# A change to a kernel

A Trainium2 kernel in Tile. Each change is traced through the code before it is run; then its result is given, and at the end why.

## The inputs

From the reference program:

~~~python
D_MODEL = 1024
BATCH = 1
SEQ = 128
DEPTH = 2
DEC_BATCH = 1
DEC_SEQ = 512
PAST_LEN = 128
GRID_W = 64
N_AH_LAYERS = (DEPTH + 1) // 2
N_ML_LAYERS = DEPTH // 2
A_HEADS = 4
A_KV_HEADS = 2
A_GROUP = A_HEADS // A_KV_HEADS
A_HEAD_DIM = 128
A_Q = A_HEADS * A_HEAD_DIM
A_KV = A_KV_HEADS * A_HEAD_DIM
Q_BLOCK = 128
ROPE_THETA = 10000.0
HY_CH = D_MODEL // 2
HY_BANDS = 8
HY_EMB = 1 + 2 * HY_BANDS
HY_W = 64
HY_TARGET = 1e-2
HY_FAST_PCT = 0.3
HY_SLOW_PCT = 1.5
HY_MAX_DECAY = math.log(HY_TARGET) / HY_FAST_PCT
HY_MIN_DECAY = math.log(HY_TARGET) / HY_SLOW_PCT
AH_IN = A_Q + 2 * A_KV + 3 * HY_CH
AH_OUT = A_Q + HY_CH
ML_HEADS = 8
ML_HEAD_DIM = D_MODEL // ML_HEADS
ML_W = ML_HEADS * ML_HEAD_DIM
ML_IN = 4 * ML_W + 4 * ML_HEADS
ML_CHUNK = 64
D_FF = 2816
NORM_EPS = 1e-6
NEG_BIG = -1e30
kernel_name = 'hybrid_diffusion_step'
~~~

The reference program's inputs, by name, type and shape:

~~~text
x_prompt: float32 [1, 128, 1024]
x_sample: float32 [1, 512, 1024]
cache_attn_k: float32 [1, 1, 128, 2, 128]
cache_attn_v: float32 [1, 1, 128, 2, 128]
state_mlstm_C: float32 [1, 1, 2, 8, 128, 128]
state_mlstm_n: float32 [1, 1, 2, 8, 128]
state_mlstm_m: float32 [1, 1, 2, 8]
c: float32 [1, 1024]
c_ctx: float32 [1024]
w_mod: float32 [2, 1024, 6144]
b_mod: float32 [2, 6144]
norm_mix_pre: float32 [2, 1024]
norm_mix_post: float32 [2, 1024]
norm_ffn_pre: float32 [2, 1024]
norm_ffn_post: float32 [2, 1024]
ffn_w_up: float32 [2, 1024, 5632]
ffn_conv_w: float32 [2, 3, 5632]
ffn_conv_b: float32 [2, 5632]
ffn_w_down: float32 [2, 2816, 1024]
ah_w_in: float32 [1, 1024, 2560]
ah_w_out: float32 [1, 1024, 1024]
attn_q_norm: float32 [1, 128]
attn_k_norm: float32 [1, 128]
hy_conv_w: float32 [1, 3, 1536]
hy_conv_b: float32 [1, 1536]
hy_w1: float32 [1, 17, 64]
hy_b1: float32 [1, 64]
hy_w2: float32 [1, 64, 64]
hy_b2: float32 [1, 64]
hy_w3: float32 [1, 64, 1024]
hy_b3: float32 [1, 1024]
hy_sin_freq: float32 [1, 2, 64]
hy_skip: float32 [1, 512]
ml_w_in: float32 [1, 1024, 4128]
ml_b_gates: float32 [1, 32]
ml_conv_w: float32 [1, 3, 2048]
ml_conv_b: float32 [1, 2048]
ml_head_norm: float32 [1, 1024]
ml_w_out: float32 [1, 1024, 1024]
~~~

## The kernel

This version passes the check below. Parts that the changes do not touch are left out, as marked.

~~~python
import math
from contextlib import ExitStack
import numpy as np
import concourse.bass as bass
import concourse.tile as tile
from concourse import mybir
from concourse._compat import with_exitstack
F32 = mybir.dt.float32
FR = mybir.dt.float32r
I32 = mybir.dt.int32
BF = mybir.dt.bfloat16
AF = mybir.ActivationFunctionType
ALU = mybir.AluOpType
AX = mybir.AxisListType
P = 128
D = 1024
KT = D // P
LS, LP = 512, 128
T = LS + LP
NTT = T // P
FF = 2816
NJ = FF // P
CUT = 384
HALVES = ((0, 1, 2), (3, 4))
EPS = 1e-6
DH = 128
NH = 4
NMH = 8
HC = 512
HE = 17
HW = 64
NEG = -1e30
MAGIC = 12582912.0
RSQ = 0x5F3759DF
VEC = {}
_n = 0
for _name, _w in (
    ("g_mix0", 8), ("g_ffn0", 8), ("g_mix1", 8), ("g_ffn1", 8),
    ("fw0", 132), ("fb0", 44), ("fw1", 132), ("fb1", 44),
    ("hw", 36), ("hb", 12), ("hskip", 4),
    ("mw", 48), ("mb", 16), ("mnorm", 8), ("gb", 1), ("m0", 1),
    ("c", 16), ("hf0", 1), ("hb1", 1), ("hf1", 1), ("hb2", 1),
    ("idst", 40), ("comb", 4), ("bm0", 48), ("bm1", 48),
):
    VEC[_name] = (_n, _n + _w)
    _n += _w
NV = _n
def bc(ap, shape):
    return ap.broadcast_to(list(shape))
class Order:
    LAT = 125.0
    TICK = 10240.0 / 3
    WARM = 1275.0
    LEAD = 2500.0
    SPARE = 7000.0
    def __init__(self):
        self.t = dict.fromkeys(("PE", "DVE", "ACT", "POOL", "SP"), 0.0)
        self.wrote = {}
        self.last = {}
        self.sides = []
        self.ready = set()
        self.cap = {"mm": 3, "aux": 2}
        self.slots = {k: [0.0] * n for k, n in self.cap.items()}
        self.fin = 0.0
        self.ticks = {}
        self.after = None
        self.dma = 0.0
        self.idle = lambda: False
    @property
    def clock(self):
        return self.t["PE"]
    @staticmethod
    def blocks(ap):
        d = ap.ap
        pitch = d[0][0] or 1
        lo = hi = ap.offset % pitch if pitch > 1 else 0
        for st, n in d[1:]:
            if st > 0:
                hi += st * (n - 1)
            else:
                lo += st * (n - 1)
        return ap.name, range(lo // P, hi // P + 1)
    def avail(self, aps):
        t = 0.0
        for ap in aps:
            nm, bl = self.blocks(ap)
            w = self.wrote.get(nm)
            if w:
                t = max([t] + [w[q] for q in bl if q in w])
        return t
    def issue(self, eng, cost, outs, ins, lat=0.0, rows=1.0):
        t = max(self.t[eng], self.avail(ins) + self.LAT)
        for o in outs + [i for i in ins if str(i.space) == bass.MemoryType.PSUM]:
            x = self.last.get(o.name)
            if x is not None and x[1] != eng:
                t = max(t, x[0] + self.LAT)
        if eng == "PE":
            q = int(t // self.TICK)
            self.ticks[q] = self.ticks.get(q, 0.0) + cost * rows
            if self.ticks.get(q - 1, 0.0) < self.WARM:
                cost *= 2
        e = t + cost
        self.t[eng] = e
        f = e + lat
        for o in outs:
            nm, bl = self.blocks(o)
            w = self.wrote.setdefault(nm, {})
            for q in bl:
                w[q] = f
        for o in list(outs) + list(ins):
            x = self.last.get(o.name)
            if x is None or x[0] < f:
                self.last[o.name] = (f, eng)
        self.fin = max(self.fin, f)
    def side_after(self, *aps):
        self.after = self.avail(aps)
    def side_free(self, ap):
        self.after = self.last[ap.name][0]
    def spawn(self, gen, after=(), low=0.0, lead=None):
        self.sides.append([max(self.clock, self.avail(after)), gen, (), low, self.LEAD if lead is None else lead])
    def when(self, s):
        r = s[2]
        if s[3] and not r:
            return max(s[0], self.t["DVE"] - s[3], self.t["ACT"] - s[3])
        t = max(s[0], self.t["DVE"] - s[4], self.t["ACT"] - s[4])
        if isinstance(r, str):
            return max(t, min(self.slots[r])) if self.slots[r] else None
        return t if all(k in self.ready for k in r) else None
    def step(self, s):
        keep, self.fin = self.fin, 0.0
        s[2] = ()
        try:
            d = next(s[1])
        except StopIteration:
            self.sides = [x for x in self.sides if x is not s]
            self.fin = keep
            return
        s[0] = max(self.fin, s[0])
        if self.after is not None:
            s[0], self.after = max(self.clock, self.after), None
        if isinstance(d, (list, str)):
            s[2] = d
        elif d is not None:
            s[0] = self.clock + d
        self.fin = keep
    def pump(self):
        while True:
            for s in self.sides:
                w = self.when(s)
                if w is not None and w <= self.clock:
                    self.step(s)
                    break
            else:
                if max(self.t["DVE"], self.t["ACT"]) > self.clock + self.SPARE or not self.idle():
                    return
    def first(self):
        return min(((w, n) for n, w in enumerate(map(self.when, self.sides)) if w is not None), default=(None, 0))
    def advance(self):
        w, n = self.first()
        assert w is not None, [(x[1].__name__, x[2]) for x in self.sides]
        self.step(self.sides[n])
    def until(self, t):
        self.pump()
        while True:
            w, n = self.first()
            if w is None or w >= max(t, self.clock):
                return
            self.step(self.sides[n])
    def need(self, keys):
        for k in keys:
            while k not in self.ready:
                self.advance()
    def drain(self):
        while self.sides:
            self.advance()
    def take(self, kind):
        while not self.slots[kind]:
            self.advance()
        self.until(min(self.slots[kind]))
    def got(self, kind, ap):
        assert self.slots[kind], ap.name
        t = min(self.slots[kind])
        self.slots[kind].remove(t)
        self.last[ap.name] = (t, "")
    def gave(self, kind, ap):
        self.slots[kind].append(self.last[ap.name][0])
class Lane:
    def __init__(self, od, engine, key):
        self.od, self.engine, self.key = od, engine, key
    def cost(self, op, outs, ins):
        n = 1
        for d in max(outs + ins, key=lambda a: a.free_size()).shape[1:]:
            n *= d
        psum = any(str(a.space) == bass.MemoryType.PSUM for a in outs + ins)
        if self.key == "DVE":
            if op in ("tensor_scalar", "tensor_copy") and not psum:
                return 0.52 * n + 70 + (60 if len(ins) > 1 else 0)
            return 1.04 * n + (130 if psum else 70)
        if self.key == "ACT":
            return 0.833 * n + 95 + (145 if len(ins) > 1 else 0)
        if op == "tensor_tensor":
            return 2.3 * n + 25
        return 1.05 * n + 25
    def __getattr__(self, op):
        f = getattr(self.engine, op)
        def call(*args, **kw):
# ... lines 207 to 211 left out
            if op == "dma_start":
                t = self.od.t
                n = outs[0].nbytes()
                self.od.issue("SP", 70.0, [], [])
                self.od.dma = max(self.od.dma, self.od.t["SP"], self.od.avail(ins)) + n / 400.0
                f_ = self.od.dma + 2000.0
                for o in outs:
                    nm, bl = self.od.blocks(o)
                    w = self.od.wrote.setdefault(nm, {})
                    for q in bl:
                        w[q] = f_
                self.od.fin = max(self.od.fin, f_)
                return r
            self.od.issue(self.key, self.cost(op, outs, ins), outs, ins)
            return r
        self.__dict__[op] = call
        return call
class Task:
    def __init__(self, run, src=None, prep=None, hold=False, keys=()):
        self.run, self.src, self.prep, self.hold, self.keys = run, src, prep, hold, keys
        self.w = None
class Bunch:
    def __init__(self, nc, od):
        self.tensor = nc.tensor
        self.vector, self.scalar = Lane(od, nc.vector, "DVE"), Lane(od, nc.scalar, "ACT")
        self.gpsimd, self.sync = Lane(od, nc.gpsimd, "POOL"), Lane(od, nc.sync, "SP")
@with_exitstack
def hybrid_step(ctx: ExitStack, tc: tile.TileContext, A: dict, O: dict):
    od = Order()
    nc = Bunch(tc.nc, od)
    ctx.enter_context(tc.manual_schedule())
    cst = ctx.enter_context(tc.tile_pool(name="cst", bufs=1))
    wp = ctx.enter_context(tc.tile_pool(name="wp", bufs=3))
    rw = ctx.enter_context(tc.tile_pool(name="rw", bufs=3))
    mw = ctx.enter_context(tc.tile_pool(name="mw", bufs=2))
    rp = ctx.enter_context(tc.tile_pool(name="rp", bufs=11))
    pp = ctx.enter_context(tc.tile_pool(name="pp", bufs=44))
    sp = ctx.enter_context(tc.tile_pool(name="sp", bufs=24))
    mmp = ctx.enter_context(tc.tile_pool(name="mmp", bufs=3, space=bass.MemoryType.PSUM))
    auxp = ctx.enter_context(tc.tile_pool(name="auxp", bufs=2, space=bass.MemoryType.PSUM))
    def const(shape, name, src=None, dt=F32):
        t = cst.tile(shape, dt, tag=name, name=name)
        if src is not None:
            nc.sync.dma_start(t, src)
        return t
    def page(name, dt=F32):
        return pp.tile([P, 648], dt, tag="pg", name=name)
    def row(name, dt=F32):
        return rp.tile([P, D], dt, tag="row", name=name)
    def small(name, n, dt=F32):
        return sp.tile([P, 8], dt, tag="sm", name=name)[:, :n]
    def mm(name):
        t = mmp.tile([P, 1024], F32, tag="mm", name=name)
        od.got("mm", t)
        return t
    def aux(name):
        t = auxp.tile([P, 512], F32, tag="aux", name=name)
        od.got("aux", t)
        return t
    def MM(out, lhsT, rhs, start=True, stop=True):
        r = nc.tensor.matmul(out, lhsT, rhs, start=start, stop=stop)
        n = 1
        for d in rhs.shape[1:]:
            n *= d
        t = max(107.0, n / 2.4 + 2.5)
        t = t if rhs.dtype == FR else max(214.0, 4 * n / 2.4 + 5.0)
        od.issue("PE", t, [out], [lhsT, rhs], 100.0, lhsT.shape[0] / P)
    def TR(out, in_, idn=None):
        r = nc.tensor.transpose(out, in_, ident if idn is None else idn)
        od.issue("PE", 107.0, [out], [in_], 100.0)
    vec = const([P, NV], "vec", A["vec"])
    ident = const([P, P], "ident", A["ident"])
    ones = const([P, P], "ones")
    nc.vector.memset(ones, 1.0)
    onesr = const([P, P], "onesr", dt=FR)
    nc.scalar.copy(onesr, ones)
    def V(name, i=0, n=1, p0=0, p1=P):
        o = VEC[name][0]
        return vec[p0:p1, o + i : o + i + n]
    def split(h, l, src, eng=None, copy=nc.scalar.copy):
        copy(h, src)
        (eng or nc.vector).tensor_tensor(l, src, h.bitcast(F32), op=ALU.subtract)
    def rsqrt(ss, n, scale, name, eps=EPS):
        v, y, q, a = (small(name + c, n) for c in "vyqa")
        nc.vector.tensor_scalar(v, ss, scale, eps, op0=ALU.mult, op1=ALU.add)
        nc.vector.tensor_scalar(y.bitcast(I32), v.bitcast(I32), -0.5, RSQ, op0=ALU.mult, op1=ALU.add)
        nc.vector.scalar_tensor_tensor(q, v, -0.5, y, op0=ALU.mult, op1=ALU.mult)
        for n in range(3):
            nc.vector.tensor_tensor(a, q, y, op=ALU.mult)
            if n < 2:
                nc.vector.scalar_tensor_tensor(q, a, 1.5, q, op0=ALU.add, op1=ALU.mult)
            nc.vector.scalar_tensor_tensor(y, a, 1.5, y, op0=ALU.add, op1=ALU.mult)
        return y
    SPLIT3 = ((0, 0), (1, 0), (0, 1))
    def mm3(out, lhs, rhs, first=True, last=True):
        for q, (a, b) in enumerate(SPLIT3):
            MM(out, lhs[a], rhs[b], first and q == 0, last and q == 2)
    def fm_part(out, w, act, c0, c1):
        for k in range(KT):
            if k % 2 == 0:
                od.until(od.avail([x[:, k * P : (k + 2) * P] for x in w] + [x[:, c0:c1] for x in act[k] + act[k + 1]]))
            mm3(out, [x[:, k * P : (k + 1) * P] for x in w], [x[:, c0:c1] for x in act[k]], k == 0, k == KT - 1)
            if k % 2:
                yield
    def fm_task(src, act, name, evac, needs=()):
        def run(w):
            od.need(needs)
            od.take("mm")
            ps = mm(name)
            yield from fm_part(ps[:, P:512], w, act, 0, CUT)
            yield from fm_part(ps[:, 512 : 512 + T - CUT], w, act, CUT, T)
            evac([(ps[:, P : P + T], 0, T)])
            od.gave("mm", ps)
        return Task(run, src)
    def fm_head(specs, act, needs_a, needs_b):
# ... lines 327 to 329 left out
        def early(n):
            def run(w):
                od.need(needs_a)
                if n % 2 == 0:
                    od.take("mm")
                    st[n] = mm(specs[n][1])
                    left[n] = min(2, n_ - n)
                st[n, "w"] = w
                o = n % 2 * 512
                yield from fm_part(st[n - n % 2][:, o : o + CUT], w, act, 0, CUT)
            return Task(run, specs[n][0], hold=n >= n_ - 3)
        def late(n):
            def run(w):
                od.need(needs_b)
                od.take("aux")
                pl = aux(specs[n][1] + "l")
                held = w is None
                yield from fm_part(pl[:, 0 : T - CUT], st[n, "w"] if held else w, act, CUT, T)
                m, o = n - n % 2, n % 2 * 512
                specs[n][2]([(st[m][:, o : o + CUT], 0, CUT), (pl[:, 0 : T - CUT], CUT, T)])
                od.gave("aux", pl)
                left[m] -= 1
                if not left[m]:
                    od.gave("mm", st[m])
                if held:
                    release()
            return Task(run, None if n >= n_ - 3 else specs[n][0])
        back = list(range(max(0, n_ - 3), n_)) + list(range(max(0, n_ - 3)))
        return [early(n) for n in range(n_)] + [late(n) for n in back]
    def fm_first(specs, act):
        st = []
        def take(n):
            def run(w):
                st.append(w)
                yield
            return Task(run, specs[n][0], hold=True)
        def all_(_):
            ps = []
            for n in range(3):
                od.take("mm")
                ps.append(mm(specs[n][1]))
            for k in range(KT):
                od.need([("k", k)])
                for n in range(3):
                    for o, c0, c1 in ((P, 0, CUT), (512, CUT, T)):
                        od.until(od.avail([x[:, k * P : (k + 1) * P] for x in st[n]] + [x[:, c0:c1] for x in act[k]]))
                        mm3(ps[n][:, o : o + c1 - c0], [x[:, k * P : (k + 1) * P] for x in st[n]],
                            [x[:, c0:c1] for x in act[k]], k == 0, k == KT - 1)
                    if k == KT - 1:
                        specs[n][2]([(ps[n][:, P : P + T], 0, T)])
                        od.gave("mm", ps[n])
                        release()
                    yield
        return [take(n) for n in range(3)] + [Task(all_)]
    def tm_tasks(lhs, src, nk, groups, name, finish, prep=None, needs=lambda k, g: (), single=False):
        out, held = [], {}
        def group(g, order):
            tiles, pss = groups[g], {}
            last = g == len(groups) - 1
            keep = KEEPL if last else KEEP
            def step(n, i):
                k = order[n]
                w, a = held[k], lhs(k, i, g)
                od.until(od.avail(list(w) + list(a)))
                for q, (x, y) in enumerate(SPLIT3):
                    for c in range(2):
                        s = slice(c * 512, c * 512 + 512)
                        MM(pss[i][:, s], a[x], w[y][:, s], n == 0 and q == 0, n == nk - 1 and q == 2)
            def make(n):
                k = order[n]
                old = g > 0 and n < KEEP
                def run(w):
                    od.need(needs(k, g))
                    if not old:
                        held[k] = w
                    if n == nk - 1 and not last and prep is not None:
                        for m in range(nk - 1, nk - 1 - KEEP, -1):
                            prep(order[m], g + 1)
                    if nk - keep <= n < nk - 1:
                        yield
                        return
                    for i in tiles:
                        if n == 0:
                            od.take("mm")
                            pss[i] = mm(f"{name}{g}_{i}")
                        for m in range(nk - keep, nk) if n == nk - 1 else (n,):
                            step(m, i)
                            if last and n == nk - 1 and i == tiles[-1]:
                                release()
                            yield
                        if n == nk - 1 and single:
                            finish(pss[i], i)
                    if n == nk - 1 and not single:
                        finish(dict(pss), tiles)
                    if old:
                        release()
                return Task(run, None if old else src(k), prep=None if prep is None or old else (lambda: prep(k, g)),
                            keys=needs(k, g), hold=n >= nk - keep)
            return [make(n) for n in range(nk)]
        order = list(range(nk))
        for g in range(len(groups)):
            out.append(group(g, order))
            order = order[: -KEEP - 1 : -1] + order[: nk - KEEP]
        return out
    KEEP = 3
    KEEPL = 2
# ... lines 436 to 438 left out
        for ps, c0, c1 in parts:
            nc.scalar.activation(z[:, c0:c1], ps, AF.Identity, bias=V(bname, m), scale=w(1))
        for ps, c0, c1 in parts:
# ... lines 442 to 452 left out
    mods = {}
    def mod_shift(l, s, pt, bias):
        m = const([P, KT, 2], f"mod_{l}{s}")
        pt3 = pt[:, 0:16].rearrange("p (k s) -> p k s", s=2)
        if bias:
            nc.vector.tensor_tensor(m, pt3, bc(V(f"bm{l}", 8 * s, 8).unsqueeze(2), [P, KT, 2]), op=ALU.add)
        src = m if bias else pt3
        if s in (1, 4):
            g = V(("g_mix" if s == 1 else "g_ffn") + str(l), 0, 8).unsqueeze(2)
            nc.vector.scalar_tensor_tensor(m, src, 1.0, bc(g, [P, KT, 2]), op0=ALU.add, op1=ALU.mult)
        elif not bias:
            nc.vector.tensor_copy(m, pt3)
        od.gave("aux", pt)
        mods[l, s] = m
        od.ready.add(("mod", l, s))
# ... lines 468 to 471 left out
    def early_load(n):
        while len(early["tiles"]) < min(n, len(early["blocks"])):
            q = len(early["tiles"])
            pool, tag = (mw, "mw") if q >= 6 else (wp, "wl" if q % 2 else "wh")
            t = pool.tile([P, 1024], F32, tag=tag, name=f"we{q}")
            nc.sync.dma_start(t.rearrange("p (j c) -> p j c", j=2), early["blocks"][q])
            early["tiles"].append(t)
    def mod_early(l, s, whole):
        st = {}
        nr = 2 if whole else 4
        def load_bias():
            st["r"] = row(f"modr{l}{s}")
            nc.sync.dma_start(st["r"][nr : nr + 1, :], A["b_mod"][l : l + 1, s * D : (s + 1) * D])
        early["bias"].append(load_bias)
        def finish():
            r = st["r"]
            yield
            yield "aux"
            pt = aux(f"modt{l}{s}")
            for k in range(KT):
                MM(pt[:, 2 * k : 2 * k + 2], r[0 : nr + 1, k * P : (k + 1) * P], V("comb", nr - 2, 2, 0, nr + 1))
            mod_shift(l, s, pt, False)
        def make(n, k):
            src = A["w_mod"][l, k * 256 : (k + 1) * 256, s * D + n * 512 : s * D + n * 512 + 512]
            src = src.rearrange("(j p) c -> p j c", p=P)
            if whole:
                q = len(early["blocks"])
                early["blocks"].append(src)
            def run(w):
                if k == 0:
                    od.take("aux")
                    st["acc"] = aux(f"mod{l}{s}{n}")
                acc = st["acc"]
                parts, c = ([early["tiles"][q]], sc) if whole else (w, scr)
                od.until(od.avail(parts))
                for j in range(2):
                    for m, x in enumerate(parts):
                        o = nr * (2 * k + j)
                        MM(acc[0:nr, :], c[:, o : o + nr], x[:, j * 512 : j * 512 + 512],
                           k == 0 and j == 0 and m == 0, k == 3 and j == 1 and m == len(parts) - 1)
                if whole and q in (1, 3, 5):
                    release()
                if k == 3:
                    nc.scalar.copy(st["r"][0:nr, n * 512 : n * 512 + 512], acc[0:nr, :])
                    od.gave("aux", acc)
                    if n == 1:
                        od.spawn(finish())
                yield
            return Task(run, None if whole else src)
        return [make(n, k) for n in range(2) for k in range(4)]
    def mod_section(l, s):
        def finish():
            yield
            if s not in (2, 5):
                yield "aux"
                pt = aux(f"modt{l}{s}")
                for k in range(KT):
                    for g in range(2):
                        MM(pt[:, 2 * k + g : 2 * k + g + 1], acc[g][:, k * P : (k + 1) * P], ones[:, 0:1])
                mod_shift(l, s, pt, True)
                return
            for g in range(2):
                t = row(f"gate{l}{s}{g}")
                h = mw.tile([P, D], FR, tag="mw", name=f"moda{l}{s}{g}")
                low = mw.tile([P, D], FR, tag="mw", name=f"modb{l}{s}{g}")
                split(h, low, acc[g])
                od.side_after(low)
                for n in range(2):
                    c = slice(n * 512, n * 512 + 512)
                    yield "aux"
                    pb = aux(f"modp{l}{s}{g}{n}")
                    MM(pb, onesr, h[:, c], True, False)
                    MM(pb, onesr, low[:, c], False, True)
                    nc.vector.tensor_tensor(t[:, c], pb, gain[:, c], op=ALU.mult)
                    od.gave("aux", pb)
                mods[l, s, g] = t
            od.ready.add(("mod", l, s))
        def load(k):
            w = mw.tile([P, D], F32, tag="mw", name=f"mw{l}{s}{k}")
            nc.sync.dma_start(w, A["w_mod"][l, k * P : (k + 1) * P, s * D : (s + 1) * D])
            return w
        w = [load(0)]
        acc = [row(f"acc{l}{s}{g}") for g in range(2)]
# ... lines 555 to 560 left out
            src = A["post_mix" if s == 2 else "post_ffn"][l : l + 1, :]
            nc.sync.dma_start(gain, src.broadcast_to([P, D]))
        for k in range(KT):
            if k + 1 < KT:
                if k:
                    od.side_free(w[k - 1])
                    yield
                w.append(load(k + 1))
            od.side_after(w[k])
            yield
            if k == 1 and s in (2, 5):
                for g, eng in enumerate((nc.vector, nc.gpsimd)):
                    for n in range(2):
                        r = acc[g][0:1, n * 512 : n * 512 + 512]
                        eng.tensor_tensor(r, r, bias[n][0:1, 0:512], op=ALU.add)
            c = sc[:, 2 * k : 2 * k + 2]
            if k == 0:
                nc.vector.tensor_scalar(acc[0], w[k], c[:, 0:1], None, op0=ALU.mult)
                nc.scalar.mul(acc[1], w[k], c[:, 1:2])
            else:
                nc.vector.scalar_tensor_tensor(acc[0], w[k], c[:, 0:1], acc[0], op0=ALU.mult, op1=ALU.add)
                nc.scalar.mul(w[k], w[k], c[:, 1:2])
                nc.gpsimd.tensor_tensor(acc[1], acc[1], w[k], op=ALU.add)
        od.side_after(*acc)
        yield
        yield from finish()
    def mod_chain(sections, keys):
        yield list(keys)
        for l, s in sections:
            yield from mod_section(l, s)
    SLACK0 = 6000.0
    SLACK1 = 2500.0
    SLACK2 = 500.0
    SLACK3 = 250.0
    SLACK4 = 1000.0
    def spawn_mods(slack, *sections, keys=()):
        def run(_):
            od.spawn(mod_chain(sections, keys), low=slack)
            yield
        return Task(run)
    def new_act(name):
        return [(page(f"{name}h{k}", FR), page(f"{name}l{k}", FR)) for k in range(KT)]
    def pre_norm(xs, tiles, l, s, act, name, key, xn):
        n = len(tiles)
        ss = small(name + "ss", n)
# ... lines 606 to 619 left out
        for i in tiles:
# ... lines 621 to 645 left out
            od.ready.add((key, l, i))
    def first_norm(xs, xT, tiles, junk):
        ss = small(f"x{tiles[0]}ss", len(tiles))
        for j, i in enumerate(tiles):
# ... lines 650 to 668 left out
    def first_mod(xT, act):
# ... lines 670 to 672 left out
        for k in range(KT):
            y = xT[k]
            nc.vector.tensor_scalar(y[:, 0:LS], y[:, 0:LS], gs[:, k, 0:1], sh[:, k, 0:1], op0=ALU.mult, op1=ALU.add)
            nc.scalar.activation(y[:, LS:T], y[:, LS:T], AF.Identity, bias=sh[:, k, 1:2], scale=gs[:, k, 1:2])
            split(act[k][0][:, 0:T], act[k][1][:, 0:T], y[:, 0:T], nc.gpsimd if k % 3 == 2 else nc.vector)
            od.ready.add(("k", k))
            yield 0
        for i in range(NTT):
            od.ready.add(("am", 0, i))
    ROWS = 4
    def boundary(pss, tiles, l, s, xs, nxt, name, key):
        n = len(tiles)
        ss = small(name + "ss", n)
        t = {}
        yield [("mod", l, s)]
        junk = page(name + "j").bitcast(BF)[:, 0:D]
        for j, i in enumerate(tiles):
            if nxt is not None and i >= ROWS:
                yield [(key, l + (s == 5), i - ROWS)]
            t[i] = row(f"{name}t{i}")
            nc.scalar.activation(junk, pss[i], AF.Square, accum_out=ss[:, j : j + 1])
            nc.vector.tensor_tensor(t[i], pss[i], mods[l, s, 0 if i < 4 else 1], op=ALU.mult)
            od.gave("mm", pss[i])
            yield 0
        od.side_after(ss)
        yield
        r = rsqrt(ss, n, 1.0 / D, name)
        for j, i in enumerate(tiles):
            nc.vector.scalar_tensor_tensor(xs[i], t[i], r[:, j : j + 1], xs[i], op0=ALU.mult, op1=ALU.add)
            yield 0
            if nxt is None:
                nc.sync.dma_start(O["y"][i * P : (i + 1) * P, :], xs[i])
        if nxt is None:
            return
        yield from pre_norm(xs, tiles, l + (s == 5), 3 if s == 2 else 0, nxt, name + "n", key, t)
# ... lines 708 to 711 left out
    PIB = float(np.nextafter(np.float32(np.pi), np.float32(0)))
    def sin_arg(ps, fname, bname, name):
        x = page(name + "x")[:HW, :T]
        k = page(name + "k")[:HW, :T]
        nc.vector.tensor_scalar(x, ps, V(bname, 0, 1, 0, HW), V(fname, 0, 1, 0, HW), op0=ALU.add, op1=ALU.mult)
        nc.vector.tensor_scalar(k, x, 1.0 / pi2, MAGIC, op0=ALU.mult, op1=ALU.add)
        nc.vector.tensor_scalar(k, k, MAGIC, None, op0=ALU.subtract)
        for cc in (C1, C2, C3):
            nc.vector.scalar_tensor_tensor(x, k, -cc, x, op0=ALU.mult, op1=ALU.add)
        nc.vector.tensor_scalar(x, x, PIB, -PIB, op0=ALU.min, op1=ALU.max)
        return x
    def block(b):
        if b == 4:
            return slice(LS, T)
        t0 = (b // 2) + 2 * P * (b % 2)
        return slice(t0, t0 + 2 * P - 1, 2)
# ... lines 728 to 776 left out
        ps = mm(f"hyf{b}")
# ... lines 778 to 791 left out
    def load_win(b):
        if b < 5:
            hy["win"][b] = page(f"win{b}")
            nc.sync.dma_start(hy["win"][b][:, 0:HC], A["hy_win"][b])
    G = []
    def filter_spectrum(ft):
# ... lines 798 to 804 left out
        ps = mm("gpp")
# ... lines 806 to 809 left out
        od.ready.add("G")
    def inline(gen):
        def run(_):
            for r in gen:
                if isinstance(r, str):
                    od.take(r)
                elif isinstance(r, list):
                    od.need(r)
                yield
        return Task(run)
# ... lines 820 to 836 left out
    def load_idft():
        hy["dfi"] = row("dfi")
        nc.sync.dma_start(hy["dfi"], A["idft_s"])
        nc.sync.dma_start(hy["dfp"][:, 256:512], A["idft_p"])
    def inverse(i, ab, yp):
        cl = (i % 2) * P
        ps = aux(f"iy{i}")
# ... lines 844 to 855 left out
        ps = aux(f"iz{i}")
# ... lines 857 to 863 left out
    def long_conv(hf):
# ... lines 865 to 872 left out
        ps = aux(f"vpp{hf}")
# ... lines 874 to 886 left out
        for ft in range(2):
            C, S = page(f"vc{ft}{hf}")[:, 0:512], page(f"vs{ft}{hf}")[:, 0:512]
# ... lines 889 to 910 left out
    def hy_out(i, z):
        yield [("y", i)]
        nc.gpsimd.tensor_tensor(vx[i][:, 0:T], z[:, 0:T], vx[i][:, 0:T], op=ALU.mult)
        mix[4 + i] = vx[i]
        od.ready.add(("mix", 4 + i))
    at = {}
    def attn_setup():
        at["rope"] = page("rope")[:, 0:512].rearrange("p (i a b) -> p i a b", i=4, a=2)
        nc.sync.dma_start(at["rope"], A["rope"])
        at["qkg"] = row("qkg")[:, 0:768].rearrange("p (a b) -> p a b", a=6)
        nc.sync.dma_start(at["qkg"], A["qk_gain"])
        at["T"] = [page(f"qkT{h}") for h in range(NH + 2)]
        at["kc"] = const([P, 2 * P], "kc", A["cache_kT"])
        at["vv"] = [page(f"vv{i}") for i in range(3)]
        at["v"] = [at["vv"][i // 2][:, (i % 2) * 256 : (i % 2) * 256 + 256] for i in range(6)]
        nc.sync.dma_start(at["v"][5], A["cache_v"])
# ... lines 927 to 974 left out
        ps = mm(f"s{nm}")
# ... lines 976 to 993 left out
        def transposed(u, p):
            kv, i, a = u
            nk = 5 if i < 4 else 1
            pt = mm(f"pt{kv}{i}{a}")
            for b in range(nk):
                TR(pt[:, b * P : (b + 1) * P], p[:, b * P : (b + 1) * P])
            pth[u] = page(f"pt{kv}{i}{a}")
            nc.scalar.copy(pth[u][:, 0 : nk * P], pt[:, 0 : nk * P])
            od.gave("mm", pt)
# ... lines 1003 to 1036 left out
    def out_proj(mix, wname, order, l, nxt, xs, halves, name):
        r = []
        key = lambda k: ("mix", l, order[k]) if l else ("mix", order[k])
        cur = {}
        def prep(k, g):
            c0, c1 = halves[g][0] * P, halves[g][-1] * P + P
            hh, hl = page(f"{name}h{k}{g}", FR), page(f"{name}l{k}{g}", FR)
            split(hh[:, 0 : c1 - c0], hl[:, 0 : c1 - c0], mix[order[k]][:, c0:c1])
            cur[g, k] = hh, hl
        for t in tm_tasks(
                lambda k, i, g: [x[:, (i - halves[g][0]) * P : (i - halves[g][0]) * P + P] for x in cur[g, k]],
                lambda k: A[wname][order[k] * P : (order[k] + 1) * P, :], KT, halves, name,
                lambda ps, t: od.spawn(boundary(ps, t, l, 2, xs, nxt(), f"{name}p{t[0]}", "af"), lead=BLEAD),
                prep=prep, needs=lambda k, g: [key(q) for q in range(KT)]):
            r += t
        return r
    def act_keys(tag, l, tiles):
        return [(tag, l, i) for i in tiles]
    def up_specs(l, act, hid):
        specs = []
        st = {}
        def gate(j):
            def f(ps):
                g = conv(ps, f"fw{l}", f"fb{l}", j, 2 * NJ, f"zg{l}{j}")
                nc.scalar.activation(g[:, 0:T], g[:, 0:T], AF.Gelu)
                st[j] = g
            return f
        def value(j):
            def f(ps):
                v = conv(ps, f"fw{l}", f"fb{l}", NJ + j, 2 * NJ, f"zu{l}{j}")
                hid[j] = page(f"hid{l}{j}")
                nc.gpsimd.tensor_tensor(hid[j][:, 0:T], st.pop(j)[:, 0:T], v[:, 0:T], op=ALU.mult)
            return f
# ... lines 1070 to 1073 left out
    NPRE, PREH = 5, 5
    def ffn(l, act, nxt, xs):
        hid, cur = {}, {}
        specs = up_specs(l, act, hid)
        ka, kb = act_keys("af", l, HALVES[0]), act_keys("af", l, HALVES[1])
        ts = fm_head(specs[:NPRE], act, ka, kb)
        ts += [fm_task(s, act, n, f) for s, n, f in specs[NPRE:]]
        def prep(k, g):
            c0, c1 = HALVES[g][0] * P, HALVES[g][-1] * P + P
            hh, hl = page(f"hh{l}{k}{g}", FR), page(f"hl{l}{k}{g}", FR)
            split(hh[:, 0 : c1 - c0], hl[:, 0 : c1 - c0], hid[k][:, c0:c1])
            cur[g, k] = hh, hl
        for t in tm_tasks(
                lambda k, i, g: [x[:, (i - HALVES[g][0]) * P : (i - HALVES[g][0]) * P + P] for x in cur[g, k]],
                lambda k: A["w_down"][l, k * P : (k + 1) * P, :], NJ, HALVES, f"dn{l}",
                lambda ps, t: od.spawn(boundary(ps, t, l, 5, xs, nxt and nxt(), f"f{l}p{t[0]}", "am"), lead=BLEAD), prep=prep):
            ts += t
        return ts
    class Lazy:
        def __init__(self, name):
            self.name, self.t = name, None
        def __call__(self):
            if self.t is None:
                self.t = new_act(self.name)
            return self.t
        def __getitem__(self, k):
            return self()[k]
    R = 40
# ... lines 1102 to 1104 left out
    def gates(parts):
        gi, gf = page("gi")[:R, :T], page("gf")[:R, :T]
        for pg, c0, c1 in parts:
            nc.scalar.activation(gi[:, c0:c1], pg[0:R], AF.Identity, bias=V("gb", 0, 1, 0, R))
            nc.scalar.activation(gf[:, c0:c1], pg[64 : 64 + R], AF.Identity, bias=V("gb", 0, 1, 64, 64 + R))
        od.spawn(gate_chain(gi, gf))
    def gate_chain(gi, gf):
# ... lines 1112 to 1160 left out
        sel = cst.tile([104, R], FR, tag="sel", name="sel")
# ... lines 1162 to 1180 left out
        ps = aux("wsp")
        MM(ps[:, 0:80], ones[:R, :], wsd.rearrange("p d h c -> p (d h c)"))
        wsb = cst.tile([P, 2, 8, 5], F32, tag="wsb", name="wsb")
# ... lines 1184 to 1189 left out
    LAG, VLAG = 2, 3
    def head_specs(h):
        def silu2(m, key, name):
            def f(ps):
                z = conv(ps, "mw", "mb", m, 16, "z" + name)
                th = page("t" + name)
                nc.scalar.activation(th[:, 0:T], z[:, 0:T], AF.Tanh, scale=0.5)
                nc.vector.scalar_tensor_tensor(z[:, 0:T], th[:, 0:T], 1.0, z[:, 0:T], op0=ALU.add, op1=ALU.mult)
                hp[h, key] = z
                if key == "k":
                    od.spawn(head_mix(h), [z[:, 0:T]], lead=MLEAD)
            return f
        def ogate(parts):
            o = page(f"mos{h}")
            nc.scalar.activation(o[:, 0:T], parts[0][0], AF.Tanh, scale=0.5)
            nc.gpsimd.tensor_scalar(o[:, 0:T], o[:, 0:T], 0.5, 0.5, op0=ALU.mult, op1=ALU.add)
            hp[h, "o"] = o
            od.ready.add(("o", h))
# ... lines 1208 to 1211 left out
        def transpose(v):
            yield
            yield "mm"
            ps = mm(f"vT{h}")
            for c in range(5):
                TR(ps[:, c * P : (c + 1) * P], v[:, c * P : (c + 1) * P])
            v1 = page(f"v1{h}")[:, 0:645].rearrange("p (c e) -> p c e", c=5)
            nc.scalar.copy(v1[:, :, 0:P], c5(ps[:, 0:T]))
            od.gave("mm", ps)
            nc.gpsimd.memset(v1[:, :, P : P + 1], 1.0)
            hp[h, "v"] = v1
        def evac(parts):
            v = page(f"mvs{h}")
            for ps, c0, c1 in parts:
                nc.scalar.copy(v[:, c0:c1], ps)
            od.spawn(transpose(v), [v], lead=TLEAD)
# ... lines 1228 to 1259 left out
        ps = mm(f"it{nm}")
# ... lines 1261 to 1273 left out
        ps = mm(f"in{nm}")
# ... lines 1275 to 1311 left out
        ps = mm(f"kT{h}")
# ... lines 1313 to 1323 left out
        ps = mm(f"ST{h}")
# ... lines 1325 to 1344 left out
        ps = mm(f"hT{h}")
# ... lines 1346 to 1357 left out
    def u_spec(m):
        def f(ps):
            z = conv(ps, "hw", "hb", m, 12, f"zh{m}")
            zz[m] = z
            if m >= 8:
                od.spawn(gated_value(m - 8, zz.pop(m - 4), zz.pop(m)), lead=HLEAD)
                if m == 8:
                    od.spawn(hyena_rest(), lead=HLEAD)
            elif m < 4:
                od.spawn(hy_out(m, zz.pop(m)), lead=OLEAD)
        return (A["w_u"][m], f"u{m}", f)
    def hyena_rest():
        for hf in range(2):
            yield from long_conv(hf)
    HLEAD = 4000.0
    QLEAD = 2500.0
    ALEAD = 5000.0
    BLEAD = 2500.0
    MLEAD = 2500.0
    TLEAD = 5000.0
    DLEAD = 2500.0
    OLEAD = 2500.0
    ms = [x for i in range(4) for x in (4 + i, 8 + i)]
    k0, k1 = act_keys("am", 0, HALVES[0]), act_keys("am", 0, HALVES[1])
    tasks.append(spawn_mods(SLACK0, (0, 3), keys=k0 + k1))
# ... lines 1383 to 1387 left out
    def begin_attn(_):
        attn_setup()
        yield
    def spawn_attn(_):
        attend()
        yield
# ... lines 1394 to 1396 left out
    xs = [None] * NTT
    def load_x(_):
        od.need([("mod", 0, 3), ("mod", 0, 4)] + [("qk", i) for i in range(NTT)])
        for i in range(NTT):
            xs[i] = row(f"x{i}")
            nc.sync.dma_start(xs[i], A["x"][i * P : (i + 1) * P, :])
        yield
# ... lines 1404 to 1407 left out
    tasks.append(spawn_mods(SLACK2, (1, 0), (1, 1), (0, 5), (1, 3), (1, 4), keys=act_keys("af", 0, range(NTT))))
    tasks += ffn(0, act1, act2, xs)
    def consts1(_):
        ml["msk"] = const([P, 2, P], "msk", A["tmask"])
        ml["n"] = const([P, 16], "ntile")
        yield
# ... lines 1414 to 1427 left out
    act3 = Lazy("a3")
    tasks += out_proj(mix1, "w_out1", list(range(8)), 1, act3, xs, HALVES, "o1")
    def fin_n(_):
        od.need([("pc", h, d) for h in range(NMH) for d in range(2)])
        nc.sync.dma_start(O["new_n"], ml["n"])
        yield
    tasks.append(Task(fin_n))
    tasks.append(spawn_mods(SLACK4, (1, 5), keys=act_keys("af", 1, range(NTT))))
    tasks += ffn(1, act3, None, xs)
    wt_tasks = [t for t in tasks if t.src is not None]
    state = {"dma": 0, "split": 0, "live": 3, "raws": 3}
    NEXT, BUFS = 1, 3
    AWAY = 0.0
    def issue(n):
        while state["dma"] < min(n, len(wt_tasks)):
            t = wt_tasks[state["dma"]]
            t.raw = rw.tile([P, 1024], F32, tag="raw", name=f"wr{state['dma']}")
            three = len(t.src.shape) == 3
            if state["dma"] >= 3:
                od.dma = max(od.dma, od.last[wt_tasks[state["dma"] - 3].raw.name][0])
            nc.sync.dma_start(t.raw.rearrange("p (j c) -> p j c", j=2) if three else t.raw, t.src)
            state["dma"] += 1
    def prefetch(ahead=NEXT):
        n = state["cur"]
        done = False
        while state["split"] < len(wt_tasks) and state["live"] < BUFS:
            q = state["split"]
            t = wt_tasks[q]
            if q <= n:
                od.need(t.keys)
            elif q > n + ahead or not all(k in od.ready for k in t.keys):
                return done
            issue(q + 1)
            if q > n and od.avail([t.raw]) > od.clock + AWAY:
                return done
            h = wp.tile([P, 1024], FR, tag="wh", name=f"wh{q}")
            l = wp.tile([P, 1024], FR, tag="wl", name=f"wl{q}")
            split(h, l, t.raw)
            t.w = (h, l)
            if t.prep is not None:
                t.prep()
            state["live"] += 1
            state["split"] += 1
            issue(state["split"] + state["raws"])
            done = True
            if ahead > NEXT:
                return done
        return done
    def release():
        state["live"] -= 1
        issue(state["split"] + state["raws"])
        prefetch()
    state["cur"] = -1
    od.idle = lambda: prefetch(9)
    def load_x0(tiles):
        for i in tiles:
            nc.sync.dma_start(xa[i], A["x"][i * P : (i + 1) * P, :])
# ... lines 1485 to 1505 left out
    nc.sync.dma_start(hy["dfp"][:, 0:256], A["dft_p"])
    xT = [page(f"xT{k}") for k in range(KT)]
    junk = page("xj").bitcast(BF)[:, 0:D]
    od.spawn(filters())
    od.spawn(first_norm(xa, xT, range(NTT), junk), [xa[0]])
    od.spawn(first_mod(xT, act0))
    for t in tasks:
        if t.src is not None:
            state["cur"] = wt_tasks.index(t)
        prefetch()
        for _ in t.run(t.w):
            od.pump()
        if t.src is not None and not t.hold:
            release()
    od.drain()
def _consts():
    f64 = np.float64
    out = {"ident": np.eye(P, dtype=np.float32)}
    def parts(n, t, f, sc=1.0):
        a = 2.0 * np.pi * (f[:, None] + 0.5) * t[None, :] / n
        return np.cos(a) * sc, np.sin(a) * sc
    f = np.arange(256, dtype=f64)
    p = np.arange(256, dtype=f64)
    s = np.zeros((2, P, 4, 256))
# ... lines 1530 to 1560 left out
    row = np.repeat(np.arange(LS // 64), 64).astype(np.float32)
    colp = np.tile(np.arange(64), LS // 64).astype(np.float32)
# ... lines 1563 to 1576 left out
def _layout(i):
    f = np.float32
    A = _consts()
    A["x"] = np.concatenate([i["x_sample"][0], i["x_prompt"][0]], 0)
    def tiles(w):
        k, m = w.shape
        return np.ascontiguousarray(w.reshape(k // P, P, m // P, P).transpose(2, 1, 0, 3)).reshape(m // P, P, k)
    def cols(v):
        return v.reshape(-1, P).T
# ... lines 1586 to 1611 left out
    vec = np.zeros((P, NV), f)
    def put(name, a):
        vec[: a.shape[0], VEC[name][0] : VEC[name][1]] = a
    for l in range(2):
# ... lines 1616 to 1631 left out
    put("hf1", i["hy_sin_freq"][0, 1][:, None])
    put("hb1", i["hy_b1"][0][:, None])
    put("hb2", i["hy_b2"][0][:, None])
    ids = np.zeros((P, 40), f)
    ids[0:40] = np.eye(40)
    ids[64:104] = np.eye(40)
    put("idst", ids)
    comb = np.zeros((5, 4), f)
    for g in range(2):
        comb[[g, 2], g] = 1.0
        comb[[g, g + 2, 4], 2 + g] = 1.0
    put("comb", comb)
    for l in range(2):
        put(f"bm{l}", cols(i["b_mod"][l]))
    A["vec"] = vec
    return {k: np.ascontiguousarray(v) for k, v in A.items()}
_OUTS = {
    "y": (T, D), "new_k": (P, 256), "new_v": (P, 256),
    "new_C": (2, 8, P, P), "new_n": (P, 16), "new_m": (16, 1),
}
def kernel(**inputs):
# ... lines 1653 to 1656 left out
    A = {k: nc.dram_tensor(f"in_{k}", a.shape, mybir.dt.from_np(a.dtype), kind="ExternalInput").ap()
         for k, a in arrays.items()}
    O = {k: nc.dram_tensor(f"out_{k}", s, F32, kind="ExternalOutput").ap() for k, s in _OUTS.items()}
# ... lines 1660 to 1673 left out
~~~

## The check

Each version is built for the chip and then run in the instruction-level simulator with its race detector on. The run must end, and the outputs must be finite and agree with the reference within bounds. A version can fail by a data race, a semaphore race, a deadlock, NaN or inf, wrong values, a read of memory that it has not written, or a refusal by the build. The simulator fills memory that was never written with NaN and refuses most reads of bytes that still belong to an earlier tile. Tile gives a tile its slot at its first write; tiles of one tag take their slots in the order in which the code first writes them, while other ready work may be reordered; a deadlock over slots is found when the kernel is built.

## Change 1, to the kernel above

~~~diff
--- before.py
+++ after.py
@@ -40,7 +40,7 @@
     ("hw", 36), ("hb", 12), ("hskip", 4),
     ("mw", 48), ("mb", 16), ("mnorm", 8), ("gb", 1), ("m0", 1),
     ("c", 16), ("hf0", 1), ("hb1", 1), ("hf1", 1), ("hb2", 1),
-    ("idst", 40), ("comb", 4), ("bm0", 48), ("bm1", 48),
+    ("idst", 40), ("comb", 4), ("half", 2), ("bm0", 48), ("bm1", 48),
 ):
     VEC[_name] = (_n, _n + _w)
     _n += _w
@@ -53,6 +53,7 @@
     WARM = 1275.0
     LEAD = 2500.0
     SPARE = 7000.0
+    TIGHT = 3000.0
     def __init__(self):
         self.t = dict.fromkeys(("PE", "DVE", "ACT", "POOL", "SP"), 0.0)
         self.wrote = {}
@@ -69,6 +70,9 @@
     @property
     def clock(self):
         return self.t["PE"]
+    @property
+    def urgent(self):
+        return any(s[5] for s in self.sides)
     @staticmethod
     def blocks(ap):
         d = ap.ap
@@ -116,8 +120,9 @@
         self.after = self.avail(aps)
     def side_free(self, ap):
         self.after = self.last[ap.name][0]
-    def spawn(self, gen, after=(), low=0.0, lead=None):
-        self.sides.append([max(self.clock, self.avail(after)), gen, (), low, self.LEAD if lead is None else lead])
+    def spawn(self, gen, after=(), low=0.0, lead=None, urgent=False):
+        t = max(self.clock, self.avail(after))
+        self.sides.append([t, gen, (), low, self.LEAD if lead is None else lead, urgent, low])
     def when(self, s):
         r = s[2]
         if s[3] and not r:
@@ -136,6 +141,9 @@
             self.fin = keep
             return
         s[0] = max(self.fin, s[0])
+        s[3] = s[6]
+        if d is True:
+            s[3], d = 0.0, None
         if self.after is not None:
             s[0], self.after = max(self.clock, self.after), None
         if isinstance(d, (list, str)):
@@ -151,7 +159,8 @@
                     self.step(s)
                     break
             else:
-                if max(self.t["DVE"], self.t["ACT"]) > self.clock + self.SPARE or not self.idle():
+                spare = self.TIGHT if self.urgent else self.SPARE
+                if max(self.t["DVE"], self.t["ACT"]) > self.clock + spare or not self.idle():
                     return
     def first(self):
         return min(((w, n) for n, w in enumerate(map(self.when, self.sides)) if w is not None), default=(None, 0))
@@ -223,9 +232,11 @@
                 self.od.fin = max(self.od.fin, f_)
                 return r
             self.od.issue(self.key, self.cost(op, outs, ins), outs, ins)
+            LOG.append((r.ins.name, self.key, self.od.t[self.key]))
             return r
         self.__dict__[op] = call
         return call
+LOG = []
 class Task:
     def __init__(self, run, src=None, prep=None, hold=False, keys=()):
         self.run, self.src, self.prep, self.hold, self.keys = run, src, prep, hold, keys
@@ -276,9 +287,11 @@
         t = max(107.0, n / 2.4 + 2.5)
         t = t if rhs.dtype == FR else max(214.0, 4 * n / 2.4 + 5.0)
         od.issue("PE", t, [out], [lhsT, rhs], 100.0, lhsT.shape[0] / P)
+        LOG.append((r.ins.name, "PE", od.t["PE"]))
     def TR(out, in_, idn=None):
         r = nc.tensor.transpose(out, in_, ident if idn is None else idn)
         od.issue("PE", 107.0, [out], [in_], 100.0)
+        LOG.append((r.ins.name, "PE", od.t["PE"]))
     vec = const([P, NV], "vec", A["vec"])
     ident = const([P, P], "ident", A["ident"])
     ones = const([P, P], "ones")
@@ -346,16 +359,19 @@
                 held = w is None
                 yield from fm_part(pl[:, 0 : T - CUT], st[n, "w"] if held else w, act, CUT, T)
                 m, o = n - n % 2, n % 2 * 512
+                if held and RB:
+                    release()
                 specs[n][2]([(st[m][:, o : o + CUT], 0, CUT), (pl[:, 0 : T - CUT], CUT, T)])
                 od.gave("aux", pl)
                 left[m] -= 1
                 if not left[m]:
                     od.gave("mm", st[m])
-                if held:
+                if held and not RB:
                     release()
             return Task(run, None if n >= n_ - 3 else specs[n][0])
         back = list(range(max(0, n_ - 3), n_)) + list(range(max(0, n_ - 3)))
         return [early(n) for n in range(n_)] + [late(n) for n in back]
+    RB = 1
     def fm_first(specs, act):
         st = []
         def take(n):
@@ -522,12 +538,27 @@
     def mod_section(l, s):
         def finish():
             yield
-            if s not in (2, 5):
+            if s not in (2, 5) and l == 0:
                 yield "aux"
                 pt = aux(f"modt{l}{s}")
                 for k in range(KT):
                     for g in range(2):
                         MM(pt[:, 2 * k + g : 2 * k + g + 1], acc[g][:, k * P : (k + 1) * P], ones[:, 0:1])
+                mod_shift(l, s, pt, True)
+                return
+            if s not in (2, 5):
+                t, a, b = mw.tile([P, D], F32, tag="mw", name=f"modf{l}{s}"), slice(0, 64), slice(64, P)
+                nc.sync.dma_start(t[a, :], acc[0][b, :])
+                nc.sync.dma_start(t[b, :], acc[1][a, :])
+                yield
+                nc.vector.tensor_tensor(t[a, :], t[a, :], acc[0][a, :], op=ALU.add)
+                FOLD.tensor_tensor(t[b, :], t[b, :], acc[1][b, :], op=ALU.add)
+                od.side_after(t)
+                yield
+                yield "aux"
+                pt = aux(f"modt{l}{s}")
+                for k in range(KT):
+                    MM(pt[:, 2 * k : 2 * k + 2], t[:, k * P : (k + 1) * P], V("half", 0, 2))
                 mod_shift(l, s, pt, True)
                 return
             for g in range(2):
@@ -564,7 +595,7 @@
             if k + 1 < KT:
                 if k:
                     od.side_free(w[k - 1])
-                    yield
+                    yield True if EAGER else None
                 w.append(load(k + 1))
             od.side_after(w[k])
             yield
@@ -579,18 +610,27 @@
                 nc.scalar.mul(acc[1], w[k], c[:, 1:2])
             else:
                 nc.vector.scalar_tensor_tensor(acc[0], w[k], c[:, 0:1], acc[0], op0=ALU.mult, op1=ALU.add)
-                nc.scalar.mul(w[k], w[k], c[:, 1:2])
+                if SUB:
+                    yield True if SUB == 2 else None
+                if PMUL:
+                    nc.gpsimd.tensor_scalar(w[k], w[k], c[:, 1:2], None, op0=ALU.mult)
+                else:
+                    nc.scalar.mul(w[k], w[k], c[:, 1:2])
                 nc.gpsimd.tensor_tensor(acc[1], acc[1], w[k], op=ALU.add)
         od.side_after(*acc)
         yield
         yield from finish()
+    SUB = 0
+    EAGER = 0
+    PMUL = 1
+    FOLD = nc.gpsimd
     def mod_chain(sections, keys):
         yield list(keys)
         for l, s in sections:
             yield from mod_section(l, s)
     SLACK0 = 6000.0
     SLACK1 = 2500.0
-    SLACK2 = 500.0
+    SLACK2 = 4000.0
     SLACK3 = 250.0
     SLACK4 = 1000.0
     def spawn_mods(slack, *sections, keys=()):
@@ -684,7 +724,7 @@
         n = len(tiles)
         ss = small(name + "ss", n)
         t = {}
-        yield [("mod", l, s)]
+        yield [("mod", l, s)] + [("mod", 1, 4)] * (l == 0 and s == 5)
         junk = page(name + "j").bitcast(BF)[:, 0:D]
         for j, i in enumerate(tiles):
             if nxt is not None and i >= ROWS:
@@ -1046,7 +1086,7 @@
         for t in tm_tasks(
                 lambda k, i, g: [x[:, (i - halves[g][0]) * P : (i - halves[g][0]) * P + P] for x in cur[g, k]],
                 lambda k: A[wname][order[k] * P : (order[k] + 1) * P, :], KT, halves, name,
-                lambda ps, t: od.spawn(boundary(ps, t, l, 2, xs, nxt(), f"{name}p{t[0]}", "af"), lead=BLEAD),
+                lambda ps, t: od.spawn(boundary(ps, t, l, 2, xs, nxt(), f"{name}p{t[0]}", "af"), lead=BLEAD, urgent=True),
                 prep=prep, needs=lambda k, g: [key(q) for q in range(KT)]):
             r += t
         return r
@@ -1086,7 +1126,7 @@
         for t in tm_tasks(
                 lambda k, i, g: [x[:, (i - HALVES[g][0]) * P : (i - HALVES[g][0]) * P + P] for x in cur[g, k]],
                 lambda k: A["w_down"][l, k * P : (k + 1) * P, :], NJ, HALVES, f"dn{l}",
-                lambda ps, t: od.spawn(boundary(ps, t, l, 5, xs, nxt and nxt(), f"f{l}p{t[0]}", "am"), lead=BLEAD), prep=prep):
+                lambda ps, t: od.spawn(boundary(ps, t, l, 5, xs, nxt and nxt(), f"f{l}p{t[0]}", "am"), lead=BLEAD, urgent=True), prep=prep):
             ts += t
         return ts
     class Lazy:
@@ -1437,6 +1477,7 @@
     wt_tasks = [t for t in tasks if t.src is not None]
     state = {"dma": 0, "split": 0, "live": 3, "raws": 3}
     NEXT, BUFS = 1, 3
+    POOLX = 0.0
     AWAY = 0.0
     def issue(n):
         while state["dma"] < min(n, len(wt_tasks)):
@@ -1462,7 +1503,9 @@
                 return done
             h = wp.tile([P, 1024], FR, tag="wh", name=f"wh{q}")
             l = wp.tile([P, 1024], FR, tag="wl", name=f"wl{q}")
-            split(h, l, t.raw)
+            at = max(od.t["ACT"], od.avail([t.raw])) + 950.0
+            slow = not od.urgent or max(od.t["POOL"], at) + POOLX > max(od.t["DVE"], at)
+            split(h, l, t.raw, nc.vector if slow else nc.gpsimd)
             t.w = (h, l)
             if t.prep is not None:
                 t.prep()
@@ -1512,8 +1555,10 @@
     for t in tasks:
         if t.src is not None:
             state["cur"] = wt_tasks.index(t)
-        prefetch()
-        for _ in t.run(t.w):
+        prefetch(0)
+        for n, _ in enumerate(t.run(t.w)):
+            if n == 0:
+                prefetch()
             od.pump()
         if t.src is not None and not t.hold:
             release()
@@ -1641,6 +1686,7 @@
         comb[[g, 2], g] = 1.0
         comb[[g, g + 2, 4], 2 + g] = 1.0
     put("comb", comb)
+    put("half", np.repeat(np.eye(2, dtype=f), P // 2, 0))
     for l in range(2):
         put(f"bm{l}", cols(i["b_mod"][l]))
     A["vec"] = vec
~~~

### Trace

1. The hunks, in order.
   - `VEC` gains `("half", 2)`, so `vec` is two columns wider.
   - `Order` gains `TIGHT`, `urgent`, two more fields per side, a `d is True` case, and a tighter threshold in `pump`.
   - `LOG` collects names in `Lane`, `MM` and `TR`.
   - `late` releases its held weights before the evacuation (`RB = 1`).
   - `mod_section` for `l == 1` and `s` not in (2, 5) folds `acc` into one `mw` tile and multiplies by `half`.
   - The second product moves to GpSimd (`PMUL`); `SUB` and `EAGER` are 0.
   - `SLACK2` becomes 4000, and `boundary(0, 5)` also waits on `("mod", 1, 4)`.
   - Both `boundary` spawns become urgent.
   - `prefetch` may split on GpSimd; the main loop calls `prefetch(0)` and then `prefetch()` after the first yield.
   - The host writes `half`.

2. Does the wider `vec` fit? Pools in bytes per partition: rp 11·4096 = 45056, pp 44·2592 = 114048, rw 12288, wp 6·4096 = 24576, mw 8192, sp 768. That is 204928 of about 212992 (208 KiB, by the Trainium skill's page on SBUF), before `cst`. NV was 32+352+52+74+20+44+96 = 670 columns, which is 2680 bytes, and is now 2688. At a 32-byte granule both occupy 2688, so nothing grows.

3. Who writes `half`? `np.repeat(np.eye(2), 64, 0)` has shape (128, 2): rows 0–63 are (1,0), rows 64–127 are (0,1). `put` fills it before `A["vec"] = vec`, and `vec` is loaded by the first `const`. `V("half", 0, 2)` therefore reads written columns.

4. Are the fold values right? `t[0:64] <- acc[0][64:128]`, then `t[0:64] += acc[0][0:64]`. `t[64:128] <- acc[1][0:64]`, then `t[64:128] += acc[1][64:128]`. For k = 0, column 0 of `pt` sums `t` rows 0–63, all of `acc[0]`; column 1 sums all of `acc[1]`. k = 3 writes columns 6:8 and k = 7 writes 14:16. `mod_shift` reads `pt[:, 0:16]` as (k, s), the old layout. All 128 rows of `t` are written by the two DMAs before the adds.

5. Are the fold operands legal? Both adds are SBUF only, with all operands in the same start quadrant (0 or 64). The moves between partitions are plain DMAs. The matmul has fp32 operands, [128,128] against [128,2], into PSUM. Each write starts its own group in one bank and nothing accumulates across the groups, so bit clearing does no harm. The adds after the DMAs depend through `t`, whose waits Tile generates.

6. Does `t` get an `mw` slot? There are two. At the end of k = 7, w[6] and w[7] hold them, and all of their readers have been emitted: DVE reads w[k] first, then the GpSimd product overwrites it, then the GpSimd add reads it. `t` takes w[6]'s slot. The next section's `load(0)` takes w[7]'s, and `load(1)` comes after `t`'s matmuls. No unread tile blocks a slot within one chain. The keys of the SLACK3 chain are left out.

7. GpSimd `tensor_scalar(w[k], w[k], c[:, 1:2], None, op0=mult)` works in place at the same elements, with a [P,1] fp32 operand. Can the next GpSimd add read stale bytes? The Trainium skill's GPSIMD page makes that hazard one of partitions written by a different core; here each core reads its own 16, and Tile tracks the dependency besides.

8. Can the new key hang? The chain is `(1,0), (1,1), (0,5), (1,3), (1,4)`, keyed on `af` 0 for all five tiles, which `boundary(0,2)` supplies before the down projection can start. At the end of the first down group, three `mm` slots are held by the waiting boundary. Group 1 calls `od.take("mm")`, which loops `advance`. The chain's `when` is finite: it needs `aux`, `mw` and `row`, never `mm`. `aux` is free, because `late` tasks return theirs. `("mod", 1, 4)` is then added, the boundary steps and gives `mm` back. No cycle appears in the host-side order.

9. Rows under that order: five `xs`, two gates for (0,5) and two `acc` make 9 while (1,3) and (1,4) run. During (0,5) itself it is 5 + 2 + 2 plus `gain`, whose tile lies in left-out lines: about 10 of 11. The boundary then needs 5 + 2 + up to 4 `t` = 11, as `ROWS = 4` bounds it. Overlap of `acc` with `t` would have made 12 or more; the new key excludes it for this chain.

10. Does the early `release()` in `late` free weights still needed? It follows the whole `fm_part`, so every matmul reading the held `h, l` has been emitted. `prefetch` inside then takes a slot whose last reader precedes it. `cur` still points at the last early task, so q > cur and `od.need` is not entered. The evacuation reads only PSUM and takes no `wh` or `wl`.

11. `prefetch(0)`: for a task with `src`, q ≤ n still splits it before `t.run(t.w)` evaluates its argument. For the first tasks cur = -1, so q = 0 returns at once; the call after a yield or in `release()` does it later. Live accounting is unchanged: 3 at the start, released at q = 1, 3, 5. In a tm group, the last task's `prep(order[m], g+1)` now precedes the next prefetch. Pages there are 19 hidden, 6 kept and 6 new, 31 of 44. With 16 activation pages after the kept parts are freed: 19 + 6 + 16 + 1 = 42. `pre_norm`'s own pages are left out, so this is tight but not shown to overflow; the boundary also starts no earlier than before.

12. Names: `RB`, `FOLD`, `PMUL` and `POOLX` are bound in `hybrid_step` before any task runs. `LOG` is module-level, and appends happen only inside calls. `r.ins.name` rests on the returned object and on left-out `__getattr__` lines. Sides are unpacked by index, and `s[3] = s[6]` restores `low`; no `True` is yielded with SUB and EAGER at 0. A weight split on GpSimd writes an FR tile from SBUF inputs, as `first_mod` already asks of GpSimd in the passing code, with the dtype unchanged.

13. Weighing: the riskiest new accesses are the fold tile `t`, closed by the two DMAs covering both halves and by w[6]'s readers being emitted already, and the wait on `("mod", 1, 4)`, closed by `take` advancing a chain that needs no `mm` slot. What remains is slot pressure on rows and pages in left-out code and the attribute `r.ins.name`. No fault follows from the printed lines, so a pass is forecast.

Verdict before the run: it passes the check (chance of passing: 82 in 100).

### Result

The version passed the check.

## Why change 1 passed

A near version deadlocked:

~~~text
DeadlockException: Deadlock detected!
Tile f0p0t2_7265 (needed by I-7267, InstTensorTensor from kernel.py::213) is waiting for a slot of tag 'row' of pool 'rp' (bufs=11); all of that tag's slots are held by acc140_6986, acc141_6987, f0p0t0_7259, f0p0t1_7262, gate050_6291, gate051_6378, x0_2786, x1_2788, x2_2790, x3_2792, x4_2794.
Tile wr119_7358 (needed by I-7359, InstDMACopy from kernel.py::213) is waiting for a slot of tag 'raw' of pool 'rw' (bufs=3); all of that tag's slots are held by wr116_7160, wr117_7306, wr118_7330.
If the tiles on a line above must be live at the same time, raise bufs= for their tag or give some of them another tag.
[cut]
~~~

From that version to this one (the hunks that bear on the fault; 7 others are left out):

~~~diff
--- before.py
+++ after.py
@@ -609,5 +631,5 @@
     SLACK0 = 6000.0
     SLACK1 = 2500.0
-    SLACK2 = 500.0
+    SLACK2 = 4000.0
     SLACK3 = 250.0
     SLACK4 = 1000.0
@@ -703,5 +725,5 @@
         ss = small(name + "ss", n)
         t = {}
-        yield [("mod", l, s)]
+        yield [("mod", l, s)] + [("mod", 1, 4)] * (l == 0 and s == 5)
         junk = page(name + "j").bitcast(BF)[:, 0:D]
         for j, i in enumerate(tiles):
~~~

The tightest place is tag `row`, which has 11 slots. While `boundary(0, 5)` runs, five `xs` tiles and two gate tiles stay live. The first half adds three `t` tiles, making 10, and `ROWS` bounds the later overlap at four, making 11. Two `acc` tiles of section (1, 4) do not fit beside three `t` tiles: 5 + 2 + 2 + 3 = 12.

The near version hit that count. Its message lists `x0_2786` to `x4_2794`, `gate050_6291`, `gate051_6378`, `acc140_6986`, `acc141_6987`, `f0p0t0_7259` and `f0p0t1_7262` as the 11 holders, with `f0p0t2_7265` waiting. Its boundary waited only on `[("mod", l, s)]`, so it could start once (0, 5) was done and (1, 4) was half-way.

The passing version appends `[("mod", 1, 4)] * (l == 0 and s == 5)`. That key is set at the end of `mod_shift`, after the fold's DMAs and adds, the last readers of `acc`, have been written. So `t` tiles come only after both `acc` slots can be freed. The chain can reach the key without the three `mm` slots that the boundary holds, since `aux` is the only PSUM tag it asks for, and `take` calls `advance`.

The rule, first writes in code order against 11 slots, comes from the check's text and the message. `SLACK2` changes only when chain steps are taken.

On a chip. No chip run of this version is shown, and a pass in the simulator leaves that open.

The trace in hindsight. The forecast was right. Step 9 decided it: the overlap of `acc` with `t` "would have made 12 or more", and the message shows exactly the twelfth tile waiting. Step 8 gave the other half, that the added wait forms no cycle through `mm`. Two side remarks go too far. Step 10 says that the evacuation "reads only PSUM", but it also reads `vec` columns and SBUF pages, as in `value`'s product; what matters is that it reads no held weights. Step 11 says that the boundary "starts no earlier than before", which is not shown: the added key delays it, while the larger `SLACK2` lets chain steps be taken sooner.

Step 5 left one check out: the GpSimd fold starts at partition 64, so partitions 64 to 79 belong to core 0 there and to core 4 in the preceding full-height add. The DMA into `t[b, :]` reads `acc[1]` and the fold needs that DMA, so the add's completion is waited for.

Steps 9, 11 and 12 rested partly on left-out lines (`gain`, the pages of `pre_norm`, `__getattr__`); the pass settles those slots and the attribute for this build.

To carry over. When a background chain and a boundary share one tag under a hand-made issue order, count every live tile of that tag at their worst overlap, and check that any added wait key comes after the last reader and is reachable without the slots the waiter holds.
